# A change to a kernel

A Trainium2 kernel in raw Bass. Each change is traced through the code before it is run; then its result is given, and at the end why.

## The inputs

From the reference program:

~~~python
D_MODEL = 1024
BATCH = 1
SEQ = 2048
DEPTH = 1
DEC_BATCH = 1
DEC_SEQ = 64
PAST_LEN = 512
CHUNK = 64
EPS = 1e-6
NEG_INF = -1e30
A_HEADS = 8
A_KV_HEADS = 2
A_HEAD_DIM = 64
A_GROUP = A_HEADS // A_KV_HEADS
A_WIDTH = A_HEADS * A_HEAD_DIM
A_KV_WIDTH = A_KV_HEADS * A_HEAD_DIM
WINDOW = 128
WIN_CHUNKS = WINDOW // CHUNK
ROPE_DIM = A_HEAD_DIM // 4
ROPE_THETA = 500000.0
ATTN_SCALE = A_HEAD_DIM ** -0.5
B_HEADS = 4
B_KEY_DIM = 128
B_VAL_DIM = 128
B_KEY_WIDTH = B_HEADS * B_KEY_DIM
B_WIDTH = B_HEADS * B_VAL_DIM
COL_SIZES = (A_WIDTH, A_KV_WIDTH, A_KV_WIDTH, A_WIDTH,
             B_KEY_WIDTH, B_KEY_WIDTH, B_WIDTH, B_WIDTH,
             D_MODEL, D_MODEL)
W_IN_COLS = (A_WIDTH + 2 * A_KV_WIDTH + A_WIDTH + 2 * B_KEY_WIDTH
             + 2 * B_WIDTH + 2 * D_MODEL)
kernel_name = 'hybrid_swa_sink_hgrn2_gated_merge_stream_step'
_drawn_inputs = setup_inputs
def setup_inputs(seed: int = 0) -> dict:
    key = jax.random.key(seed)
    ks = jax.random.split(key, 16)
    f32 = jnp.float32
    nrm = jax.random.normal
    return {
        'x_prompt': nrm(ks[0], (BATCH, SEQ, D_MODEL), f32),
        'x_sample': nrm(ks[1], (DEC_BATCH, DEC_SEQ, D_MODEL), f32),
        'cache_attn_k': nrm(ks[2], (DEPTH, DEC_BATCH, WINDOW, A_KV_HEADS, A_HEAD_DIM), f32),
        'cache_attn_v': nrm(ks[3], (DEPTH, DEC_BATCH, WINDOW, A_KV_HEADS, A_HEAD_DIM), f32),
        'state_hgrn': 0.5 * nrm(ks[4], (DEPTH, DEC_BATCH, B_HEADS, B_KEY_DIM, B_VAL_DIM), f32),
        'norm_gain': 1.0 + 0.01 * nrm(ks[5], (DEPTH, D_MODEL), f32),
        'w_in': nrm(ks[6], (DEPTH, D_MODEL, W_IN_COLS), f32) * D_MODEL ** -0.5,
        'attn_sinks': 0.5 * nrm(ks[7], (DEPTH, A_HEADS), f32),
        'hgrn_lb_logits': 0.1 * nrm(ks[8], (DEPTH + 1, B_KEY_WIDTH), f32),
        'hgrn_norm_gain': 1.0 + 0.01 * nrm(ks[9], (DEPTH, B_WIDTH), f32),
        'w_branch_a': nrm(ks[10], (DEPTH, A_WIDTH, D_MODEL), f32) * A_WIDTH ** -0.5,
        'w_branch_b': nrm(ks[11], (DEPTH, B_WIDTH, D_MODEL), f32) * B_WIDTH ** -0.5,
        'w_out': nrm(ks[12], (DEPTH, D_MODEL, D_MODEL), f32) * D_MODEL ** -0.5,
        'final_norm_gain': 1.0 + 0.01 * nrm(ks[13], (D_MODEL,), f32),
    }
def setup_inputs(seed=0):
    import zlib
    import numpy as np
    out = dict(_drawn_inputs(seed))
    spreads = {}
    factors = {'norm_gain': 5.022, 'attn_sinks': 8.0, 'hgrn_norm_gain': 8.0, 'final_norm_gain': 5.483}
    for name, (base, spread) in spreads.items():
        noise = np.random.default_rng([zlib.crc32(name.encode()), seed]).standard_normal(out[name].shape)
        drawn = base * np.exp(spread * noise) if base else spread * noise
        out[name] = __import__('jax').numpy.asarray(drawn.astype(out[name].dtype))
    for name, factor in factors.items():
        out[name] = (out[name] * factor).astype(out[name].dtype)
    return out
~~~

## The kernel

This version passes the check below. Parts that the changes do not touch are left out, as marked.

~~~python
from contextlib import ExitStack
import concourse.mybir as mybir
F32 = mybir.dt.float32
F32R = mybir.dt.float32r
BF16 = mybir.dt.bfloat16
I32 = mybir.dt.int32
ACT = mybir.ActivationFunctionType
ALU = mybir.AluOpType
AX = mybir.AxisListType
P = 128
D_MODEL = 1024
SEQ, DEC_SEQ = 2048, 64
CHUNK = 64
EPS = 1e-6
NEG_INF = -1e30
WINDOW = 128
HEAD_DIM = 64
A_KV = 2
A_GROUP = 4
ATTN_SCALE = HEAD_DIM ** -0.5
ROPE_DIM = HEAD_DIM // 4
ROPE_THETA = 500000.0
PAST_LEN = 512
B_HEADS = 4
CHUNKS = (SEQ + DEC_SEQ) // CHUNK
GROUPS = 3
NCH = CHUNKS // GROUPS
T = NCH * CHUNK
SUBS = [(0, 6), (6, NCH)]
KT = D_MODEL // P
TILES = [(i * P, min(P, T - i * P)) for i in range((T + P - 1) // P)]
NT = len(TILES)
MERGES = D_MODEL // P
START = 16
BLOCKS = (["ak", "av", "bf0"] + [f"aq{j}" for j in range(A_GROUP)]
          + [f"{n}{h}" for h in range(B_HEADS) for n in ("bf", "bq", "bi", "bg")][1:]
          + [f"ag{j}" for j in range(A_GROUP)]
          + [f"{n}{j}" for j in range(MERGES) for n in ("ma", "mb", "wab")]
          + [f"wo{hf}{kp}" for hf in range(2) for kp in range(KT // 2)])
NB = len(BLOCKS)
BLOCK = {n: b for b, n in enumerate(BLOCKS)}
SLOTS = 4
SLOT = [b % SLOTS for b in range(NB - SLOTS)] + list(range(SLOTS))
def before(b):
    older = [c for c in range(b) if SLOT[c] == SLOT[b]]
    return (older[-1], 0) if older else (max(c for c in range(NB) if SLOT[c] == SLOT[b]), 1)
def nth_in_slot(b):
    return sum(SLOT[c] == SLOT[b] for c in range(b))
PER_SLOT = [sum(s == k for s in SLOT) for k in range(SLOTS)]
X_STEPS = [[(kind, s, 0) for kind in ("x_square", "x_sum", "x_split")] for s in range(2)]
FINISH = 0
OUT_BANKS = [3, 4, 5, 0, 1, 2]
def steps(last):
    out = []
    def block(n):
        return [("proj", n, 0), ("proj", n, 1)]
    hgrn = [["kend_t0", "kend_t1"], ["v_t0", "v_t1"], ["scores_b0", "scores_b1"], ["update0"],
            [], ["read_out0", "read_out1"], [], ["sum_sq0", "sum_sq1"]]
    def recurrence(n, h):
        return [(k[:-1], h, int(k[-1])) for k in hgrn[n]] if h >= 0 else []
    out += X_STEPS[1][:1] + [("proj", "ak", 0)] + X_STEPS[1][1:] + [("proj", "av", 0), ("proj", "bf0", 0)]
    out += [("proj", n, 1) for n in ("ak", "av", "bf0")]
    for n in ["aq0", "aq1"]:
        out += block(n)
    out += [("v_win", r, 0) for r in range(3)] + [("k_win", 0, 0)]
    for n in ["aq2", "aq3"]:
        out += block(n)
    heads = [s for h in range(B_HEADS) for n in ("bf", "bq", "bi", "bg") for s in block(f"{n}{h}")]
    for n, s in list(enumerate(heads))[2:]:
        out.append(s)
        h, i, k = n // 8, n % 8, (n - 2) // 2
        chunk = [("attend", k - 2, 0)]
        if n % 2 == 0:
            chunk = [("probs_t", k - 2, 0), ("scores", k, 0), ("softmax", k, 0)]
        chunk = [t for t in chunk if 0 <= t[1] < NCH]
        out += recurrence(i, h - 1) + chunk if i == 0 else chunk + recurrence(i, h - 1)
        if n % 2 == 0 and 0 <= k - 1 < NCH:
            out.append(("normalise", k - 1, 0))
        if i == 4:
            out.append(("keys", h, 0))
        if i == FINISH and h >= 2:
            out.append(("finish", h - 2, 0))
    gates = [s for j in range(A_GROUP) for s in block(f"ag{j}")]
    for n, s in enumerate(gates):
        out.append(s)
        out += recurrence(n, B_HEADS - 1)
        if n == FINISH:
            out.append(("finish", B_HEADS - 2, 0))
    out.append(("finish", B_HEADS - 1, 0))
    for j in range(MERGES):
        out += [(n, j, s) for n in ("ma", "mb", "ya", "yb") for s in range(2)]
    prepare = {1: X_STEPS[0][:1], 2: X_STEPS[0][1:]}
    for p in range(KT):
        out.append(("out", p // 4, p % 4))
        if not last:
            out += prepare.get(p, [])
    return out
def banks(step):
    kind, a, b = step
    return {"v_win": [7 - a], "k_win": [4], "scores": [3, 4], "probs_t": [5], "attend": [6],
            "kend_t": [7 - b], "v_t": [7 - b], "scores_b": [7 - b], "update": [3, 4, 5, 7],
            "read_out": [7 - b], "sum_sq": [7 - b], "x_sum": [6 + a]}.get(kind, [])
def plan(last):
    count, use, proj = [0] * 8, {}, 0
    place = {}
    for s in steps(last):
        if s[0] in ("proj", "ma", "mb", "ya", "yb"):
            bs, proj = [proj % 3], proj + 1
        elif s[0] == "out":
            bs = OUT_BANKS if s[2] == 0 else []
        else:
            bs = banks(s)
        place[s] = bs
        for b in bs:
            use[s, b] = count[b]
            count[b] += 1
    return use, place, count
PLAN = {last: plan(last) for last in (False, True)}
USES = PLAN[False][2]
PRIOR = [int(b == 6) for b in range(8)]
UPDATE_BANKS = {3: [0, 2, 4, 6], 4: [1, 3, 5, 7], 5: [8, 10], 7: [9]}
UPDATE_BANK = {c: b for b, cs in UPDATE_BANKS.items() for c in cs}
def program(nc, x, x_t, w, cache_k, cache_v, state, norm_gain, sinks, lb_logits, hgrn_gain, final_gain,
# ... lines 124 to 128 left out
    def sb(name, shape, dt=F32, at=None):
        size = 2 if dt == BF16 else 4
        for n in shape[1:]:
            size *= n
        size = (size + 31) // 32 * 32
        if at is None:
            at = top[0]
            top[0] += size
        return nc.alloc_sbuf_tensor_at(name, shape, dt, offset=at), at, at + size
    def own(name, shape, dt=F32, at=None):
        return sb(name, shape, dt, at)[0]
    x_hi = own("x_hi", [P, KT, T], F32R)
    x_lo, at_x_lo, _ = sb("x_lo", [P, KT, T], F32R)
    x_raw = own("x_raw", [P, KT, T], F32, at_x_lo)
    ga_hi, at_ga_hi, _ = sb("ga_hi", [P, NCH, A_GROUP, CHUNK], F32R)
# ... lines 144 to 151 left out
    w_hi, w_lo, w_raw = [], [], []
# ... lines 153 to 204 left out
    pb = [nc.alloc_psum_tensor(f"bank{b}", [P, 512], F32) for b in range(8)]
    full = [nc.alloc_semaphore(f"bank{b}_full") for b in range(8)]
    read = [nc.alloc_semaphore(f"bank{b}_read") for b in range(8)]
    sem = nc.alloc_semaphore
    w_landed = [sem(f"w_landed{s}") for s in range(SLOTS)]
    w_high, w_split = sem("w_high"), sem("w_split")
# ... lines 211 to 225 left out
    x_squared, x_added, x_summed = [[sem(f"{n}{s}") for s in range(2)]
                                    for n in ("x_squared", "x_added", "x_summed")]
    x_scaled, x_high, x_split = sem("x_scaled"), sem("x_high"), sem("x_split")
    gain_in = sem("gain_in")
    res_in = [sem(f"res_in{i}") for i in range(NT)]
    summed, y_root, y_made, y_out = sem("summed"), sem("y_root"), sem("y_made"), sem("y_out")
    act_step, dve_step = sem("act_step"), sem("dve_step")
    def use(g, last, step, b):
        if g is None:
            return 0
        return PRIOR[b] + USES[b] * g + PLAN[last][0][step, b]
    def wait_full(eng, g, last, step, b):
        eng.wait_ge(full[b], use(g, last, step, b) + 1)
    def wait_read(eng, g, last, step, b):
        eng.wait_ge(read[b], START + use(g, last, step, b) + 1)
    def wait_bank_free(eng, g, last, step, b):
        eng.wait_ge(read[b], START + use(g, last, step, b))
    def bank_of(last, step):
        return PLAN[last][1][step][0]
    def sub(s):
        return SUBS[s][0] * CHUNK, SUBS[s][1] * CHUNK
    def last_step_of(b):
        n = BLOCKS[b]
        if n.startswith("wab"):
            return ("yb", int(n[3:]), 1)
        if n[:2] in ("ma", "mb"):
            return (n[:2], int(n[2:]), 1)
        return ("proj", n, 1)
    def groups(eng, body):
        with eng.Fori(0, GROUPS - 1) as g:
            body(g, False)
        body(GROUPS - 1, True)
    def add_squares(eng, s, gn):
        n = sub(s)[1] - sub(s)[0]
        v = x_acc[:, s, :, 0:n]
        for q in range(1, 4):
            eng.wait_ge(x_squared[s], 4 * gn + q + 1)
            eng.tensor_tensor(v, v, x_sq[:, (3 * s + q - 1) % 2, :, 0:n], ALU.add).then_inc(x_added[s], 1)
            eng.wait_ge(x_added[s], 3 * gn + q)
        eng.tensor_tensor(v[:, 0], v[:, 0], v[:, 1], ALU.add).then_inc(x_summed[s], 1)
    block = ctx.enter_context(nc.Block())
    @block.sync
    def _(sp):
        def load_block(g, b, slots_wait, last=False):
            if slots_wait:
                c, back = before(b)
                gg = g - back
                if BLOCKS[c].startswith("wo"):
                    hf, kp = int(BLOCKS[c][2]), int(BLOCKS[c][3])
                    sp.wait_ge(piece_used, 8 * gg + 4 * hf + kp + 1)
                else:
                    s = last_step_of(c)
                    wait_full(sp, gg, last, s, bank_of(last, s))
            sp.dma_start(w_raw[SLOT[b]][:], w[b]).then_inc(w_landed[SLOT[b]], 16)
        def fetch_x(g, s):
            lo, hi = sub(s)
            for q in range(4):
                k = slice(2 * q, 2 * q + 2)
                sp.dma_start(x_raw[:, k, lo:hi], x_t[g, :, k, lo:hi]).then_inc(x_landed[s][q], 16)
        fetch_x(0, 0)
        sp.dma_start(gain[:], norm_gain).then_inc(gain_in, 16)
        load_block(0, 0, False)
        fetch_x(0, 1)
        load_block(0, 1, False)
        load_block(0, 2, False)
        for t, a in ((carry_k, cache_k), (carry_v, cache_v), (ident, identity), (caus, causal),
                     (gain_b, hgrn_gain), (sink, sinks), (logit, lb_logits), (carry_s, state),
                     (fgain, final_gain)):
            sp.dma_start(t[:], a).then_inc(consts_in, 16)
        load_block(0, 3, False)
        def body(g, last):
            sp.wait_ge(q_roped, START + A_GROUP * g)
            sp.dma_start(cos[:], rope_cos[g]).then_inc(rope_in, 16)
            sp.dma_start(sin[:], rope_sin[g]).then_inc(rope_in, 16)
            sp.wait_ge(row_max, START + NCH * g)
            sp.dma_start(amask[:], first_mask[g]).then_inc(flags_in, 16)
            sp.wait_ge(last_made, START + B_HEADS * g)
            sp.dma_start(keep[:], keep_state[g]).then_inc(flags_in, 16)
            for b in range(SLOTS, NB):
                load_block(g, b, True, last)
                if b == NB - 6 and not last:
                    s = ("mb", MERGES - 1, 1)
                    wait_full(sp, g, last, s, bank_of(last, s))
                    fetch_x(g + 1, 0)
                    fetch_x(g + 1, 1)
                if b == NB - 5:
                    s = ("yb", MERGES - 1, 1)
                    wait_full(sp, g, last, s, bank_of(last, s))
                    for i, (t0, n) in enumerate(TILES):
                        sp.dma_start(res[0:n, i, :], x[g, t0:t0 + n, :]).then_inc(res_in[i], 16)
            if not last:
                for b in range(SLOTS):
                    load_block(g + 1, b, True)
            for i, (t0, n) in enumerate(TILES):
                sp.wait_ge(y_made, NT * g + i + 1)
                sp.dma_start(y[g, t0:t0 + n, :], res[0:n, i, :]).then_inc(y_out, 16)
        groups(sp, body)
        sp.wait_ge(y_out, START + 16 * NT * GROUPS)
        sp.wait_ge(windows_out, 16 * 4 * GROUPS)
        sp.wait_ge(first_out, START + 16 * B_HEADS * GROUPS)
        sp.wait_ge(last_out, START + 16 * B_HEADS * GROUPS)
    @block.gpsimd
    def _(pool):
        for signal in (*read, raw_free, f_used, finished, merged, gated_a, first_out, last_out, y_out,
                       row_max, q_roped, last_made):
            pool.sem_inc(signal, START)
        def body(g, last):
            for b in range(NB):
                if b == 2:
                    add_squares(pool, 1, g)
                s = SLOT[b]
                pool.wait_ge(w_high, NB * g + b + 1)
                pool.tensor_tensor(w_lo[s][:], w_raw[s][:], w_hi[s][:].bitcast(F32),
                                   ALU.subtract).then_inc(w_split, 1)
        groups(pool, body)
    @block.scalar
    def _(act):
        links = [0]
        def link(ins):
            links[0] += 1
            ins.then_inc(act_step, 1)
            act.wait_ge(act_step, links[0])
        def high(g, b):
            s = SLOT[b]
            act.wait_ge(w_landed[s], 16 * (PER_SLOT[s] * g + nth_in_slot(b) + 1))
            act.activation(w_hi[s][:], w_raw[s][:], ACT.Copy).then_inc(w_high, 1)
        def prepare_x(step, g, gn, last):
            kind, s, _ = step
            lo, hi = sub(s)
            n = hi - lo
            if kind == "x_square":
                for q in range(4):
                    act.wait_ge(x_landed[s][q], 16 * (gn + 1))
                    dst = x_acc[:, s, :, 0:n]
                    if q:
                        k = 3 * s + q - 1
                        dst = x_sq[:, k % 2, :, 0:n]
                        if k >= 2:
                            act.wait_ge(*((x_added[s], 3 * gn + q - 2) if q == 3 else (x_summed[0], gn + 1)))
                    act.activation(dst, x_raw[:, 2 * q:2 * q + 2, lo:hi], ACT.Square).then_inc(x_squared[s], 1)
            elif kind == "x_sum":
                b = 6 + s
                wait_full(act, g, last, step, b)
                act.activation(x_acc[:, s, 1, 0:n], pb[b][:, 0:n], ACT.Sqrt, scale=1.0 / D_MODEL,
                               bias=eps[:]).then_inc(read[b], 1)
            else:
                for q in range(4):
                    k = slice(2 * q, 2 * q + 2)
                    act.wait_ge(x_scaled, 8 * gn + 4 * s + q + 1)
                    act.activation(x_hi[:, k, lo:hi], x_raw[:, k, lo:hi], ACT.Copy).then_inc(x_high, 1)
        act.wait_ge(consts_made, 1)
        act.activation(root[:], eps[:], ACT.Sqrt)
        for step in X_STEPS[0]:
            prepare_x(step, None, 0, False)
            if step[0] == "x_square":
                high(0, 0)
        high(0, 1)
        act.wait_ge(lb_max, 1)
        act.activation(logit[:], logit[:], ACT.Exp).then_inc(lb_exp, 1)
        def body(g, last):
            act.sem_clear(act_step)
            links[0] = 0
            seen = set()
            def ahead(n):
                b = BLOCK[n]
                if b in seen:
                    return
                seen.add(b)
                if b + 2 < NB:
                    high(g, b + 2)
                elif not last:
                    high(g + 1, b + 2 - NB)
            for step in steps(last):
                kind, a, s = step
                if kind == "proj":
                    if step != ("proj", "bf0", 0):
                        ahead(a)
                    bank = bank_of(last, step)
                    lo, hi = sub(s)
                    src = pb[bank][:, 0:hi - lo]
                    n = a[:2]
                    if n in ("ak", "aq"):
                        i = 0 if n == "ak" else 1 + int(a[2:])
                        wait_full(act, g, last, step, bank)
                        if s == 0:
                            act.wait_ge(raw_free, START + 5 * g + i)
                            if n == "ak":
                                act.wait_ge(gated_a, START + 2 * A_GROUP * g)
                        act.activation(raw[:, lo:hi], src, ACT.Copy).then_inc(read[bank], 1)
                    elif n == "av":
                        wait_full(act, g, last, step, bank)
                        act.activation(v_t[:, CHUNK + lo:CHUNK + hi], src, ACT.Copy).then_inc(read[bank], 1)
# ... lines 418 to 475 left out
                elif kind in ("kend_t", "v_t"):
                    b = banks(step)[0]
                    dst = kend_tok if kind == "kend_t" else v_tok
                    wait_full(act, g, last, step, b)
                    if s == 0:
                        act.activation(dst[:, 0:4, :], pb[b][:].rearrange("p (i d) -> p i d", i=4),
                                       ACT.Copy).then_inc(read[b], 1)
                    else:
                        act.activation(dst[:, 4, :], pb[b][:, 0:P], ACT.Copy)
                        act.activation(dst[0:CHUNK, 5, :], pb[b][0:CHUNK, P:2 * P],
                                       ACT.Copy).then_inc(read[b], 1)
                elif kind == "read_out":
                    b = banks(step)[0]
                    lo, hi = (0, 512) if s == 0 else (512, T)
                    if s == 0:
                        act.wait_ge(first_made, B_HEADS * g + a + 1)
# ... lines 492 to 498 left out
                elif kind == "sum_sq":
                    b = banks(step)[0]
                    lo, hi = (0, 512) if s == 0 else (512, T)
                    wait_full(act, g, last, step, b)
                    act.activation(rs[:, lo:hi], pb[b][:, 0:hi - lo], ACT.Sqrt, scale=1.0 / P,
                                   bias=eps[:]).then_inc(read[b], 1)
                elif kind in ("ma", "mb"):
                    ahead(f"{kind}{a}")
                    bank = bank_of(last, step)
                    lo, hi = sub(s)
                    dst = sig_a if kind == "ma" else sig_b
                    wait_full(act, g, last, step, bank)
                    if kind == "ma" and s == 0:
                        act.wait_ge(merged, START + 2 * MERGES * g + 2 * a)
                        if a == 0:
                            act.wait_ge(windows_out, 16 * 4 * (g + 1))
                    act.activation(dst[:, lo:hi], pb[bank][:, 0:hi - lo], ACT.Sigmoid).then_inc(read[bank], 1)
                elif kind == "ya":
                    ahead(f"wab{a}")
                elif kind == "out":
                    ahead(f"wo{a}{s}")
                elif kind.startswith("x_"):
                    prepare_x(step, g, g + 1 - step[1], last)
            for i, (t0, n) in enumerate(TILES):
                act.wait_ge(summed, NT * g + i + 1)
                link(act.activation(scratch[0:n, :], res[0:n, i, :], ACT.Square,
                                    accum_out=yss[0:n, i:i + 1]))
                act.activation(yss[0:n, i:i + 1], yss[0:n, i:i + 1], ACT.Sqrt, scale=1.0 / D_MODEL,
                               bias=eps[0:n, :]).then_inc(y_root, 1)
        groups(act, body)
    @block.vector
    def _(dve):
        links = [0]
        def link(ins):
            links[0] += 1
            ins.then_inc(dve_step, 1)
            dve.wait_ge(dve_step, links[0])
        def prepare_x(step, g, gn, last):
            kind, s, _ = step
            lo, hi = sub(s)
            n = hi - lo
            if kind == "x_square":
                if s == 0:
                    add_squares(dve, 0, gn)
            elif kind == "x_split":
                rms = x_acc[:, s, 1, 0:n]
                wait_read(dve, g, last, ("x_sum", s, 0), 6 + s)
                link(dve.reciprocal(rms, rms))
                def low(q):
                    k = slice(2 * q, 2 * q + 2)
                    dve.wait_ge(x_high, 8 * gn + 4 * s + q + 1)
                    return dve.tensor_tensor(x_lo[:, k, lo:hi], x_raw[:, k, lo:hi],
                                             x_hi[:, k, lo:hi].bitcast(F32), ALU.subtract)
                for q in range(4):
                    for kt in (2 * q, 2 * q + 1):
                        v = x_raw[:, kt, lo:hi]
                        ins = dve.scalar_tensor_tensor(out=v, in0=v, scalar=gain[:, kt:kt + 1], in1=rms,
                                                       op0=ALU.mult, op1=ALU.mult)
                    ins.then_inc(x_scaled, 1)
                    if q:
                        low(q - 1).then_inc(x_split, 1)
                low(3).then_inc(x_split, 1)
        dve.memset(eps[:], EPS)
        dve.memset(ones[:], 1.0)
        dve.memset(start_f[:], 0.0)
        link(dve.memset(end_one[:], 0.0))
        dve.memset(end_one[:, CHUNK - 1:T:CHUNK], 1.0).then_inc(consts_made, 1)
        dve.wait_ge(consts_made, 1)
        dve.wait_ge(gain_in, 16)
        for step in X_STEPS[0]:
            prepare_x(step, None, 0, False)
        dve.wait_ge(consts_in, 16 * 9)
        link(dve.tensor_scalar(neg_sink[:], sink[:], -1.0, None, ALU.mult))
        link(dve.tensor_tensor(lb[:], logit[:, 0, :], logit[:, 1, :], ALU.max))
        dve.tensor_tensor(logit[:], logit[:], lb[:, None, :].broadcast_to([P, 2, 4]),
                          ALU.subtract).then_inc(lb_max, 1)
        dve.wait_ge(lb_exp, 1)
        link(dve.tensor_tensor(lb[:], logit[:, 0, :], logit[:, 1, :], ALU.add))
        link(dve.reciprocal(lb[:], lb[:]))
        link(dve.tensor_tensor(lb[:], lb[:], logit[:, 0, :], ALU.mult))
        link(dve.tensor_scalar(one_lb[:], lb[:], -1.0, 1.0, ALU.mult, ALU.add))
        def split(hi, lo, val):
            link(dve.tensor_copy(hi, val))
            return dve.tensor_tensor(lo, val, hi.bitcast(F32), ALU.subtract)
        def final_norm(g, i):
            n = TILES[i][1]
            dve.wait_ge(y_root, NT * g + i + 1)
            link(dve.reciprocal(yss[0:n, i:i + 1], yss[0:n, i:i + 1]))
            dve.scalar_tensor_tensor(out=res[0:n, i, :], in0=res[0:n, i, :], scalar=yss[0:n, i:i + 1],
                                     in1=fgain[0:n, :], op0=ALU.mult, op1=ALU.mult).then_inc(y_made, 1)
        def rotate(dst, first):
            v = "p (c t) -> p c t"
            link(dve.tensor_tensor(dst, raw[:].rearrange(v, t=CHUNK), cos[:].rearrange(v, t=CHUNK), ALU.mult))
            link(dve.stream_shuffle(swap[:], raw[:], [i ^ (ROPE_DIM // 2) for i in range(32)]))
            dve.tensor_tensor(swap[:], swap[:], sin[:], ALU.mult).then_inc(raw_free, 1)
            dve.wait_ge(raw_free, START + first)
            return dve.tensor_tensor(dst, dst, swap[:].rearrange(v, t=CHUNK), ALU.add)
        def body(g, last):
            dve.sem_clear(dve_step)
            links[0] = 0
            for step in steps(last):
                kind, a, s = step
                if kind == "proj":
                    bank = bank_of(last, step)
                    lo, hi = sub(s)
                    src = pb[bank][:, 0:hi - lo]
                    n = a[:2]
                    if n == "ak" and s == 1:
                        for r in range(2):
                            wait_read(dve, g, last, ("proj", a, r), bank_of(last, ("proj", a, r)))
                        dve.wait_ge(rope_in, 32 * (g + 1))
                        link(dve.tensor_copy(k_rot[:, 0:CHUNK], carry_k[:]))
# ... lines 611 to 618 left out
                    elif n == "aq" and s == 1:
                        j = int(a[2:])
                        for r in range(2):
                            wait_read(dve, g, last, ("proj", a, r), bank_of(last, ("proj", a, r)))
                        if j == 0:
                            dve.wait_ge(y_out, START + 16 * NT * g)
                        rotate(q_rot[:, :, j, :], 5 * g + 2 + j).then_inc(q_roped, 1)
                        dve.wait_ge(q_roped, START + A_GROUP * g + j + 1)
                    elif n == "bf" and s == 1:
                        h = int(a[2:])
                        for r in range(2):
                            wait_read(dve, g, last, ("proj", a, r), bank_of(last, ("proj", a, r)))
                        link(dve.tensor_scalar(f[:, 0:T], f[:, 0:T], one_lb[:, h:h + 1], lb[:, h:h + 1],
                                               ALU.mult, ALU.add))
# ... lines 633 to 712 left out
                elif kind == "update":
# ... lines 714 to 719 left out
                    for c in range(NCH):
# ... lines 721 to 738 left out
                        elif c == UPDATE_BANKS[b][-1]:
                            ins.then_inc(read[b], 1)
                            wait_read(dve, g, last, step, b)
                        else:
                            link(ins)
                elif kind == "finish":
# ... lines 745 to 748 left out
                    for r in range(2):
                        b = ("proj", f"bg{h}", r)
                        wait_read(dve, g, last, b, bank_of(last, b))
                    link(dve.reciprocal(rs[:], rs[:]))
# ... lines 753 to 756 left out
                elif kind == "ya":
                    bank = bank_of(last, step)
                    lo, hi = sub(s)
                    wait_full(dve, g, last, step, bank)
                    wait_read(dve, g, last, ("ma", a, s), bank_of(last, ("ma", a, s)))
                    dve.tensor_tensor(sig_a[:, lo:hi], sig_a[:, lo:hi], pb[bank][:, 0:hi - lo],
                                      ALU.mult).then_inc(read[bank], 1)
                elif kind == "yb":
                    bank = bank_of(last, step)
                    lo, hi = sub(s)
                    wait_full(dve, g, last, step, bank)
                    wait_read(dve, g, last, ("mb", a, s), bank_of(last, ("mb", a, s)))
# ... lines 769 to 771 left out
                    wait_read(dve, g, last, ("ya", a, s), bank_of(last, ("ya", a, s)))
                    link(dve.tensor_tensor(sig_a[:, lo:hi], sig_a[:, lo:hi], sig_b[:, lo:hi], ALU.add))
                    if a == 0 and s == 0:
                        dve.wait_ge(finished, START + B_HEADS * (g + 1))
                    split(m_hi[:, a, lo:hi], m_lo[:, a, lo:hi], sig_a[:, lo:hi]).then_inc(merged, 1)
                elif kind == "out" and s == 3:
                    for i, (t0, n) in enumerate(TILES):
                        b = OUT_BANKS[i]
                        r = res[0:n, i, 512 * a:512 * a + 512]
                        wait_full(dve, g, last, ("out", a, 0), b)
                        dve.wait_ge(res_in[i], 16 * (g + 1))
                        dve.tensor_tensor(r, r, pb[b][0:n, :], ALU.add).then_inc(read[b], 1)
                        if a == 1:
                            wait_read(dve, g, last, ("out", 1, 0), b)
                            dve.sem_inc(summed, 1)
                            if i:
                                final_norm(g, i - 1)
                elif kind.startswith("x_"):
                    prepare_x(step, g, g + 1 - step[1], last)
            final_norm(g, NT - 1)
        groups(dve, body)
    @block.tensor
    def _(pe):
        def three_pass(out, w_h, w_l, m_h, m_l, first, last_of_bank):
            pe.matmul(out, w_h, m_h, start=first, stop=False)
            pe.matmul(out, w_h, m_l, start=False, stop=False)
            return pe.matmul(out, w_l, m_h, start=False, stop=last_of_bank)
        def prepare_x(step, g, gn, last):
            kind, s, _ = step
            if kind == "x_sum":
                lo, hi = sub(s)
                b = 6 + s
                pe.wait_ge(x_summed[s], gn + 1)
                wait_bank_free(pe, g, last, step, b)
                pe.matmul(pb[b][:, 0:hi - lo], ones[:], x_acc[:, s, 0, 0:hi - lo],
                          start=True, stop=True).then_inc(full[b], 1)
        pe.wait_ge(consts_made, 1)
        for step in X_STEPS[0]:
            prepare_x(step, None, 0, False)
        def body(g, last):
            for step in steps(last):
                kind, a, s = step
                if kind == "proj" or kind in ("ma", "mb"):
                    b = BLOCK[a if kind == "proj" else f"{kind}{a}"]
                    bank = bank_of(last, step)
                    lo, hi = sub(s)
                    if s == 0:
                        pe.wait_ge(w_split, NB * g + b + 1)
                    wait_bank_free(pe, g, last, step, bank)
                    for k in range(KT):
                        if a == "ak" and k % 2 == 0:
                            pe.wait_ge(x_split, 8 * g + 4 * s + k // 2 + 1)
                        ins = three_pass(pb[bank][:, 0:hi - lo], w_hi[SLOT[b]][:, k, :], w_lo[SLOT[b]][:, k, :],
                                         x_hi[:, k, lo:hi], x_lo[:, k, lo:hi], k == 0, k == KT - 1)
                    ins.then_inc(full[bank], 1)
                elif kind in ("ya", "yb"):
                    b = BLOCK[f"wab{a}"]
                    bank = bank_of(last, step)
                    lo, hi = sub(s)
                    c0, c1 = SUBS[s]
                    if s == 0:
                        pe.wait_ge(w_split, NB * g + b + 1)
                        if kind == "ya":
                            pe.wait_ge(gated_a, START + 2 * A_GROUP * (g + 1))
                        else:
                            pe.wait_ge(finished, START + B_HEADS * (g + 1))
                    wait_bank_free(pe, g, last, step, bank)
                    for k in range(4):
                        if kind == "ya":
                            out = pb[bank][:, 0:hi - lo].rearrange("p (c t) -> p c t", t=CHUNK)
                            m_h, m_l = ga_hi[:, c0:c1, k, :], ga_lo[:, c0:c1, k, :]
                        else:
                            out = pb[bank][:, 0:hi - lo]
                            m_h, m_l = gb_hi[:, k, lo:hi], gb_lo[:, k, lo:hi]
                        kk = k + 4 * (kind == "yb")
                        ins = three_pass(out, w_hi[SLOT[b]][:, kk, :], w_lo[SLOT[b]][:, kk, :],
                                         m_h, m_l, k == 0, k == 3)
                    ins.then_inc(full[bank], 1)
# ... lines 850 to 938 left out
                elif kind == "read_out":
# ... lines 940 to 944 left out
                    wait_bank_free(pe, g, last, step, b)
                    tiles = range(4) if s == 0 else (4, 5)
                    for k, i in enumerate(tiles):
                        n = TILES[i][1]
                        pe.matmul(pb[b][:, k * P:k * P + n], v_tok[0:n, i, :], sc_t[0:n, i, 0:n],
                                  start=(k == 0), stop=False, skip_group_check=True)
                    chunks = range(8) if s == 0 else range(8, NCH)
                    for k, c in enumerate(chunks):
                        ins = pe.matmul(pb[b][:, k * CHUNK:(k + 1) * CHUNK], st[:, c, :],
# ... lines 954 to 956 left out
                elif kind == "sum_sq":
                    b = banks(step)[0]
                    lo, hi = (0, 512) if s == 0 else (512, T)
                    wait_read(pe, g, last, ("read_out", a, s), 7 - s)
                    wait_bank_free(pe, g, last, step, b)
                    pe.matmul(pb[b][:, 0:hi - lo], ones[:], sq[:, lo:hi], start=True, stop=True).then_inc(full[b], 1)
                elif kind == "out":
                    b = BLOCK[f"wo{a}{s}"]
                    pe.wait_ge(w_split, NB * g + b + 1)
                    if a == 0:
                        pe.wait_ge(merged, START + 2 * MERGES * g + 4 * (s + 1))
                    wh = w_hi[SLOT[b]][:].rearrange("p k c -> p (k c)")
                    wl = w_lo[SLOT[b]][:].rearrange("p k c -> p (k c)")
                    for i, (t0, n) in enumerate(TILES):
                        bank = OUT_BANKS[i]
                        if s == 0:
                            wait_bank_free(pe, g, last, step, bank)
                        for k in range(2):
                            kt = 2 * s + k
                            mh, ml = m_hi[:, kt, t0:t0 + n], m_lo[:, kt, t0:t0 + n]
                            cols = slice(512 * k, 512 * k + 512)
                            pe.matmul(pb[bank][0:n, :], mh, wh[:, cols], start=(kt == 0), stop=False)
                            pe.matmul(pb[bank][0:n, :], mh, wl[:, cols], start=False, stop=False)
                            ins = pe.matmul(pb[bank][0:n, :], ml, wh[:, cols], start=False, stop=(kt == KT - 1))
                        if s == 3:
                            ins.then_inc(full[bank], 1)
                    pe.drain().then_inc(piece_used, 1)
                elif kind.startswith("x_"):
                    prepare_x(step, g, g + 1 - step[1], last)
        groups(pe, body)
    ctx.close()
def rope_tables():
    import numpy as np
    half = ROPE_DIM // 2
    inv = np.power(np.float32(ROPE_THETA), -np.arange(half, dtype=np.float32) * np.float32(2.0 / ROPE_DIM))
    pos = np.concatenate([PAST_LEN + np.arange(DEC_SEQ), np.arange(SEQ)]).astype(np.float32)
    ang = (inv.astype(np.float32)[:, None] * pos[None, :]).astype(np.float32).astype(np.float64)
    cos = np.ones((HEAD_DIM, pos.size), np.float32)
    sin = np.zeros((HEAD_DIM, pos.size), np.float32)
    cos[:half], cos[half:ROPE_DIM] = np.cos(ang), np.cos(ang)
    sin[:half], sin[half:ROPE_DIM] = -np.sin(ang), np.sin(ang)
    return [np.ascontiguousarray(np.tile(t, (A_KV, 1)).reshape(P, GROUPS, T).transpose(1, 0, 2))
            for t in (cos, sin)]
def layouts(i):
    import numpy as np
    w_in, w_ba, w_bb, w_out = i["w_in"][0], i["w_branch_a"][0], i["w_branch_b"][0], i["w_out"][0]
    def heads(rows):
        return rows.reshape(A_KV, A_GROUP, HEAD_DIM, -1).transpose(1, 0, 2, 3).reshape(A_GROUP, P, -1)
    def tiled(cols):
        return cols.reshape(KT, P, P).transpose(1, 0, 2)
    cut = np.split(w_in, np.cumsum([512, 128, 128, 512, 512, 512, 512, 512, D_MODEL]), axis=1)
    names = ["aq", "ak", "av", "ag", "bq", "bf", "bi", "bg", "ma", "mb"]
    cut = dict(zip(names, cut))
    by_head = {n: heads(np.ascontiguousarray(cut[n].T)) for n in ("aq", "ag")}
# ... lines 1011 to 1013 left out
    for n in BLOCKS:
        if n in ("ak", "av"):
            blocks.append(tiled(cut[n]))
        elif n[:2] in ("aq", "ag"):
            blocks.append(tiled(by_head[n[:2]][int(n[2:])].T))
        elif n.startswith("wab"):
            c = slice(P * int(n[3:]), P * (int(n[3:]) + 1))
            blocks.append(np.concatenate([w_a[:, :, c], w_b[:, :, c]]).transpose(1, 0, 2))
        elif n.startswith("wo"):
            hf, kp = int(n[2]), int(n[3])
            rows = w_out[2 * P * kp:2 * P * (kp + 1), 512 * hf:512 * (hf + 1)]
            blocks.append(rows.reshape(2, P, 512).transpose(1, 0, 2).reshape(P, KT, P))
        else:
            c = slice(P * int(n[2:]), P * (int(n[2:]) + 1))
            blocks.append(tiled(cut[n[:2]][:, c]))
    x = np.concatenate([i["x_sample"][0], i["x_prompt"][0]]).reshape(GROUPS, T, D_MODEL)
# ... lines 1030 to 1052 left out
OUTPUTS = {
# ... lines 1054 to 1056 left out
def kernel(**inputs):
# ... lines 1058 to 1062 left out
    args = {n: nc.dram_tensor(f"in_{n}", a.shape, mybir.dt.from_np(a.dtype), kind="ExternalInput").ap()
            for n, a in arrays.items()}
    outs = {n: nc.dram_tensor(f"out_{n}", shape, F32, kind="ExternalOutput").ap() for n, shape in OUTPUTS.items()}
# ... lines 1066 to 1076 left out
~~~

## The check

Each version is built for the chip and then run in the instruction-level simulator with its race detector on. The run must end, and the outputs must be finite and agree with the reference within bounds. A version can fail by a data race, a semaphore race, a deadlock, NaN or inf, wrong values, a read of memory that it has not written, or a refusal by the build. The simulator fills memory that was never written with NaN and refuses most reads of bytes that still belong to an earlier tile.

## Change 1, to the kernel above

~~~diff
--- before.py
+++ after.py
@@ -47,7 +47,8 @@
 def nth_in_slot(b):
     return sum(SLOT[c] == SLOT[b] for c in range(b))
 PER_SLOT = [sum(s == k for s in SLOT) for k in range(SLOTS)]
-X_STEPS = [[(kind, s, 0) for kind in ("x_square", "x_sum", "x_split")] for s in range(2)]
+X_EARLY = [("x_square", 0, 0), ("x_sum", 0, 0), ("x_split", 0, 0), ("x_square", 1, 0)]
+X_LATE = [("x_sum", 1, 0), ("x_split", 1, 0)]
 FINISH = 0
 OUT_BANKS = [3, 4, 5, 0, 1, 2]
 def steps(last):
@@ -58,7 +59,7 @@
             [], ["read_out0", "read_out1"], [], ["sum_sq0", "sum_sq1"]]
     def recurrence(n, h):
         return [(k[:-1], h, int(k[-1])) for k in hgrn[n]] if h >= 0 else []
-    out += X_STEPS[1][:1] + [("proj", "ak", 0)] + X_STEPS[1][1:] + [("proj", "av", 0), ("proj", "bf0", 0)]
+    out += [("proj", "ak", 0)] + X_LATE + [("proj", "av", 0), ("proj", "bf0", 0)]
     out += [("proj", n, 1) for n in ("ak", "av", "bf0")]
     for n in ["aq0", "aq1"]:
         out += block(n)
@@ -89,11 +90,10 @@
     out.append(("finish", B_HEADS - 1, 0))
     for j in range(MERGES):
         out += [(n, j, s) for n in ("ma", "mb", "ya", "yb") for s in range(2)]
-    prepare = {1: X_STEPS[0][:1], 2: X_STEPS[0][1:]}
     for p in range(KT):
+        if not last:
+            out += {0: X_EARLY[:1], 1: X_EARLY[1:3], 2: X_EARLY[3:]}.get(p, [])
         out.append(("out", p // 4, p % 4))
-        if not last:
-            out += prepare.get(p, [])
     return out
 def banks(step):
     kind, a, b = step
@@ -263,6 +263,12 @@
             eng.tensor_tensor(v, v, x_sq[:, (3 * s + q - 1) % 2, :, 0:n], ALU.add).then_inc(x_added[s], 1)
             eng.wait_ge(x_added[s], 3 * gn + q)
         eng.tensor_tensor(v[:, 0], v[:, 0], v[:, 1], ALU.add).then_inc(x_summed[s], 1)
+    def x_low(eng, gn, s, q):
+        lo, hi = sub(s)
+        k = slice(2 * q, 2 * q + 2)
+        eng.wait_ge(x_high, 8 * gn + 4 * s + q + 1)
+        return eng.tensor_tensor(x_lo[:, k, lo:hi], x_raw[:, k, lo:hi], x_hi[:, k, lo:hi].bitcast(F32),
+                                 ALU.subtract)
     block = ctx.enter_context(nc.Block())
     @block.sync
     def _(sp):
@@ -329,14 +335,24 @@
         for signal in (*read, raw_free, f_used, finished, merged, gated_a, first_out, last_out, y_out,
                        row_max, q_roped, last_made):
             pool.sem_inc(signal, START)
+        def low(g, b):
+            s = SLOT[b]
+            pool.wait_ge(w_high, NB * g + b + 1)
+            pool.tensor_tensor(w_lo[s][:], w_raw[s][:], w_hi[s][:].bitcast(F32), ALU.subtract).then_inc(w_split, 1)
         def body(g, last):
-            for b in range(NB):
+            for b in range(2, NB):
+                low(g, b)
                 if b == 2:
-                    add_squares(pool, 1, g)
-                s = SLOT[b]
-                pool.wait_ge(w_high, NB * g + b + 1)
-                pool.tensor_tensor(w_lo[s][:], w_raw[s][:], w_hi[s][:].bitcast(F32),
-                                   ALU.subtract).then_inc(w_split, 1)
+                    for q in range(4):
+                        x_low(pool, g, 1, q).then_inc(x_split, 1)
+                if b == NB - 5 and not last:
+                    add_squares(pool, 1, g + 1)
+            if not last:
+                low(g + 1, 0)
+                low(g + 1, 1)
+        low(0, 0)
+        add_squares(pool, 1, 0)
+        low(0, 1)
         groups(pool, body)
     @block.scalar
     def _(act):
@@ -375,9 +391,9 @@
                     act.activation(x_hi[:, k, lo:hi], x_raw[:, k, lo:hi], ACT.Copy).then_inc(x_high, 1)
         act.wait_ge(consts_made, 1)
         act.activation(root[:], eps[:], ACT.Sqrt)
-        for step in X_STEPS[0]:
+        for step in X_EARLY:
             prepare_x(step, None, 0, False)
-            if step[0] == "x_square":
+            if step == X_EARLY[0]:
                 high(0, 0)
         high(0, 1)
         act.wait_ge(lb_max, 1)
@@ -518,7 +534,7 @@
                 elif kind == "out":
                     ahead(f"wo{a}{s}")
                 elif kind.startswith("x_"):
-                    prepare_x(step, g, g + 1 - step[1], last)
+                    prepare_x(step, g, g if step in X_LATE else g + 1, last)
             for i, (t0, n) in enumerate(TILES):
                 act.wait_ge(summed, NT * g + i + 1)
                 link(act.activation(scratch[0:n, :], res[0:n, i, :], ACT.Square,
@@ -544,20 +560,16 @@
                 rms = x_acc[:, s, 1, 0:n]
                 wait_read(dve, g, last, ("x_sum", s, 0), 6 + s)
                 link(dve.reciprocal(rms, rms))
-                def low(q):
-                    k = slice(2 * q, 2 * q + 2)
-                    dve.wait_ge(x_high, 8 * gn + 4 * s + q + 1)
-                    return dve.tensor_tensor(x_lo[:, k, lo:hi], x_raw[:, k, lo:hi],
-                                             x_hi[:, k, lo:hi].bitcast(F32), ALU.subtract)
                 for q in range(4):
                     for kt in (2 * q, 2 * q + 1):
                         v = x_raw[:, kt, lo:hi]
                         ins = dve.scalar_tensor_tensor(out=v, in0=v, scalar=gain[:, kt:kt + 1], in1=rms,
                                                        op0=ALU.mult, op1=ALU.mult)
                     ins.then_inc(x_scaled, 1)
-                    if q:
-                        low(q - 1).then_inc(x_split, 1)
-                low(3).then_inc(x_split, 1)
+                    if q and s == 0:
+                        x_low(dve, gn, s, q - 1).then_inc(x_split, 1)
+                if s == 0:
+                    x_low(dve, gn, s, 3).then_inc(x_split, 1)
         dve.memset(eps[:], EPS)
         dve.memset(ones[:], 1.0)
         dve.memset(start_f[:], 0.0)
@@ -565,7 +577,7 @@
         dve.memset(end_one[:, CHUNK - 1:T:CHUNK], 1.0).then_inc(consts_made, 1)
         dve.wait_ge(consts_made, 1)
         dve.wait_ge(gain_in, 16)
-        for step in X_STEPS[0]:
+        for step in X_EARLY:
             prepare_x(step, None, 0, False)
         dve.wait_ge(consts_in, 16 * 9)
         link(dve.tensor_scalar(neg_sink[:], sink[:], -1.0, None, ALU.mult))
@@ -784,11 +796,12 @@
                         if a == 1:
                             wait_read(dve, g, last, ("out", 1, 0), b)
                             dve.sem_inc(summed, 1)
-                            if i:
+                            if i and last:
                                 final_norm(g, i - 1)
                 elif kind.startswith("x_"):
-                    prepare_x(step, g, g + 1 - step[1], last)
-            final_norm(g, NT - 1)
+                    prepare_x(step, g, g if step in X_LATE else g + 1, last)
+            for i in range(NT - 1 if last else 0, NT):
+                final_norm(g, i)
         groups(dve, body)
     @block.tensor
     def _(pe):
@@ -806,7 +819,7 @@
                 pe.matmul(pb[b][:, 0:hi - lo], ones[:], x_acc[:, s, 0, 0:hi - lo],
                           start=True, stop=True).then_inc(full[b], 1)
         pe.wait_ge(consts_made, 1)
-        for step in X_STEPS[0]:
+        for step in X_EARLY:
             prepare_x(step, None, 0, False)
         def body(g, last):
             for step in steps(last):
@@ -982,7 +995,7 @@
                             ins.then_inc(full[bank], 1)
                     pe.drain().then_inc(piece_used, 1)
                 elif kind.startswith("x_"):
-                    prepare_x(step, g, g + 1 - step[1], last)
+                    prepare_x(step, g, g if step in X_LATE else g + 1, last)
         groups(pe, body)
     ctx.close()
 def rope_tables():
~~~

### Trace

1. Hunks in order.
   - `X_STEPS` becomes `X_EARLY` (x_square/x_sum/x_split of half 0, x_square of half 1) and `X_LATE` (x_sum, x_split of half 1).
   - `steps`: the group starts with `ak` half 0, then `X_LATE`. The tail puts x_square 0 before out p=0, x_sum/x_split 0 before p=1 and x_square 1 before p=2.
   - `x_low` is a shared helper over `x_lo`, `x_raw`, `x_hi` and `x_high`.
   - Pool: blocks 0 and 1 are lowered one body early. It takes half 1's `x_low` (`x_split`), and `add_squares(pool, 1, ...)` moves.
   - Scalar, vector and tensor: the prologue runs `X_EARLY`, and gn is g for late steps, g+1 otherwise.
   - Vector: lows only for s == 0. `final_norm` trails the body in non-last groups.

2. Constants. NCH=11 and T=704, so the halves are 0:384 and 384:704. `BLOCKS` has 3+4+15+4+24+8 = 58 entries. ma7=47, mb7=48, wab7=49, wo00=50, wo03=53, wo13=57.

3. Bank plan. `x_sum` 0 uses bank 6 and `x_sum` 1 bank 7. Per non-last group, bank 6 has 11 attends and then x_sum 0, index 11. Prior is 1 from the prologue, which takes use 0 with g None. x_sum 1 remains bank 7's first use in a group. The out steps use 0 to 5 only. `x_sum` 0 moves from after p=2 to before p=1 without passing another use of bank 6, so its counts hold. The last group omits it, and no later group depends on that count.

4. Prologue: does any engine block? The scalar queue does x_square 0, high(0,0), x_sum 0, x_split 0, x_square 1, high(0,1). Pool does low(0,0) (`w_high` >= 1), `add_squares(pool, 1, 0)`, low(0,1). In x_square 1, q=1 and q=2 wait `x_summed[0]` >= 1, raised by the vector engine's add. q=3 waits `x_added[1]` >= 1, raised by Pool after `x_squared[1]` >= 2, which q=0 and q=1 give. high(0,1) follows and low(0,1) can go. PE needs `x_summed[0]`. It runs through.

5. Group start. PE `ak` half 0 needs `w_split` >= 58g+1, met by low(0,0) or the preceding body's low(g,0). Scalar: `ahead("ak")` gives high(g,2), then the raw copy, x_sum 1, x_split 1. Pool: low(g,2) waits `w_high` 58g+3, which that `ahead` supplies before anything needing Pool. Its `x_low` waits 8g+5..8g+8 on `x_high`; the scalar copies give those after the vector engine's `x_scaled` 8g+5..8g+8. That split waits only on read[7]. `ak` half 1 then gets `x_split` 8g+5..8g+8. low(g,3) waits high(g,3) from `ahead("av")`. For block 3, `aq0`, PE waits 58g+4. Nothing here points backwards.

6. Does handing `x_low` to Pool leave an in-place race? `x_lo` and `x_raw` share bytes. Pool writes slice k after `x_high`, whose increment belongs to the scalar copy that read the slice; that copy waited for the vector scale. Different q take disjoint kt. PE reads after `x_split`. The next `fetch_x` overwrites the bytes only after mb7 half 1 is full, and the PSUM and TensorE pages of the Trainium skill state that matmuls complete in program order. The operands are SBUF, so Pool's lack of a PSUM port does not matter.

7. `x_split` now has two incrementers. Could a vector increment satisfy a wait meant for Pool's? For s=0 of g, the vector engine gives 8g+1..4. PE consumes 8g+4 in `ak` half 0 before x_sum 1; Pool's first increment hangs off that x_sum through full[7], read[7], `x_scaled`, `x_high`. The next vector increment follows x_sum 0 in the tail, after PE has waited 8g+8. The two sets cannot interleave.

8. Tail, g=0. Scalar: ma7 gives high(49), mb7 high(50), ya7 high(51); x_square 0; out p=0 high(52); x_sum 0, x_split 0; p=1 high(53); x_square 1; p=2 high(54). x_square 0 waits `x_landed[0]` >= 32. Sync issues that fetch after load 52 and mb7's full, neither depending on these scalar steps. Its q=3 waits for the vector add, which follows yb7; yb7's block 49 is already high. PE x_sum 0 waits that add; the vector split waits read[6]. All advance.

9. Does Pool at `b == NB - 5` hang? It completes low(0,53) first, and high(53) precedes x_square 1 on the scalar queue. Then q=0 and q=1 feed the first add, which releases q=3. PE out(0,3) needs `w_split` 54, already given by low(53). high(54) awaits load 54, which needs `piece_used` 3 from out(0,2), which needs only low(52). Pool's closing low(1,0) and low(1,1) meet highs from `ahead("wo12")` and `ahead("wo13")`. Loads 0 and 1 of the next group need only pieces wo10 and wo11.

10. `x_sq` and `x_acc` lifetimes. For half 1, k=3 and k=5 use buffer 1, k=4 buffer 0. `x_summed[0]` >= gn+1 closes the vector reads; `x_added[1]` >= 3gn+1 closes Pool's read of k=3. For the next half 0, k=0 and k=1 have no wait, but the scalar queue passed x_sum 1, whose full[7] follows `x_summed[1]`. `x_acc[:, 1]` stays live across the body boundary. Its last old reader, the scaling by rms, precedes `x_scaled` 8g+8, which the scalar queue waited for. Pool waits `x_added` between dependent adds, closing the cross-core warning.

11. One question remains about addresses. x_square 0 formerly followed high(53), whose load waits for yb7; now the landing proves only mb7. If `x_acc` or `x_sq` shared bytes with `ga` or `gb`, or `scratch` with half 1's live data, this would race. The allocation lines of those names are left out, so no printed line shows such a sharing.

12. `final_norm` after the steps: `summed` is raised for all six tiles before the vector engine waits `y_root`. The scalar tail reaches its squares after its own steps, none waiting for `y_made`. Sync loads blocks 0 to 3 of g+1 before `y_made`. `res` is rewritten only after `y_root`, past the scalar read. In the last group the range is 5..5, the rest interleaved as printed. Every `dve_step` increment is waited before the clear.

13. Forecast: it passes. The riskiest new access is Pool's in-place `x_low` on half 1, closed by `eng.wait_ge(x_high, 8 * gn + 4 * s + q + 1)`. The residual doubt is the unprinted placement of `x_sq`, `x_acc` and `scratch`.

Verdict before the run: it passes the check (chance of passing: 77 in 100).

### Result

The version passed the check.

## Why change 1 passed

A near version deadlocked:

~~~text
DeadlockException: Deadlock detected!
simulate(): machine quiescent with 7 timeline(s) still parked — deadlock:
  Core 0: ACT waits for PL, PL waits for ACT.
  The program has branches, so an instruction said to be still to come may never run.
  Core 0: ACT is stuck at I-2219 (Activation, kernel.py:381): x_added1 (Sem160) is 3 and must be >= 4. PL I-945 (TensorTensor, kernel.py:263) would add 1, but comes 4 instructions after I-933, where PL is stuck; 2 more instructions would add to it.
[cut]
~~~

From that version to this one:

~~~diff
--- before.py
+++ after.py
@@ -346,5 +346,5 @@
                     for q in range(4):
                         x_low(pool, g, 1, q).then_inc(x_split, 1)
-                if b == NB - 3 and not last:
+                if b == NB - 5 and not last:
                     add_squares(pool, 1, g + 1)
             if not last:
~~~

The tail is the weak place: the scalar queue runs x_square 1 before `("out", 0, 2)`, and its q=3 waits `x_added[1]` at 3gn+1. Pool's adds must therefore follow no block whose `high` comes after x_square 1. Here `if b == NB - 5 and not last` gives b=53. `low(g, 53)` needs high(53), issued by `ahead("wo01")` at p=1, before x_square 1, so Pool reaches the adds.

With `NB - 3` the adds follow low(54) and low(55). high(54) comes from `ahead("wo02")` at p=2, behind x_square 1 on the same scalar queue. The scalar engine waits for Pool and Pool for the scalar engine. The message fits group 0: 3·1+1 = 4, `x_added1 (Sem160) is 3`, and two further adds complete the three per call. I-2219 is the q=3 square and I-945 the first add; I-933 is likely low(0,54), since the message does not name its block.

The rule, from the code and the message: a wait early in an in-order queue cannot depend on an instruction later in that queue. Block 53 is the last that qualifies.

On a chip. No chip run of this version is shown, and a pass in the simulator leaves that open.

The trace in hindsight. The forecast was right. Step 9 decided it: high(53) precedes x_square 1, and high(54), given in step 8, comes after it. The near run confirms that this order matters.

Two statements are false. Step 3 gives bank 6 "11 attends and then x_sum 0, index 11"; `banks` also puts v_win 1 there and, for each of the four heads, kend_t, v_t, scores_b, read_out and sum_sq with b = 1, so 32 uses precede x_sum 0 and its index is 32. The move still passes no other use of bank 6, so that conclusion stands. Step 9 says out(0,2) "needs only low(52)"; for a == 0 the code also waits `merged` at START + 16g + 12. The vector engine can raise that without high(54), so the conclusion stands.

Step 11 rested on left-out allocation lines. The pass settles its doubt for the simulator: no race over `x_sq`, `x_acc` or `scratch` was reported.

To carry over. When a side task on one queue is placed inside a loop that another queue feeds, list the last feeding instruction issued before the consumer's wait, and check that the loop index of the side task does not exceed it.
